# A change to a kernel

A Trainium2 kernel in raw Bass. Each change is traced through the code before it is run; then its result is given, and at the end why.

## The inputs

From the reference program:

~~~python
D_MODEL = 1024
BATCH = 1
SEQ = 256
DEPTH = 2
HEAD_DIM = 64
DIL_PAIRS = ((128, 1), (512, 4), (2048, 16))
N_DIL_GROUPS = len(DIL_PAIRS)
DIL_HEADS_PER_GROUP = 4
DIL_HEADS = N_DIL_GROUPS * DIL_HEADS_PER_GROUP
SB_HEADS = 4
DIL_WIDTH = DIL_HEADS * HEAD_DIM
SB_WIDTH = SB_HEADS * HEAD_DIM
DIL_OUT_WIDTH = DIL_HEADS_PER_GROUP * HEAD_DIM
N_BRANCHES = 2
IN_COLS = 3 * DIL_WIDTH + 3 * SB_WIDTH + N_BRANCHES * D_MODEL
D_FF = 2816
CONV_WIDTH = 3
ROPE_THETA = 500000.0
ROPE_DIM = HEAD_DIM // 4
Q_BLOCK = 128
NORM_EPS = 1e-5
MAX_POS_OFFSET = 4096
MASK_VALUE = -1e30
CHUNK = 64
N_MEM = 256
EPS = 1e-6
NEG_INF = -1e30
H_A = 8
DH_A = 64
D_LAT = 128
H_IDX = 8
DH_IDX = 64
TOPK_MAX = 256
H_B = 4
DH_B = 64
H_C = 16
H_C_KV = 2
G_C = H_C // H_C_KV
DH_C = 64
WINDOW = 128
WIN_CHUNKS = WINDOW // CHUNK
BAND = (WIN_CHUNKS + 1) * CHUNK
H_X = 4
DH_X = 64
D_FF_2 = 4 * D_MODEL
N_BUCKETS = 32
MAX_DIST = 1024
H_BIAS = H_A + H_B + H_C
N_EVEN = (DEPTH + 1) // 2
N_ODD = DEPTH // 2
def setup_inputs(seed=0):
    out = dict(first_inputs(seed))
    for name, value in second_inputs(seed + 1).items():
        if name != "x":
            out[name + "_2"] = value
    return out
def setup_inputs(seed=0):
    import zlib
    import numpy as np
    out = dict(_drawn_inputs(seed))
    spreads = {}
    factors = {'od_sinks_2': 8.0}
    for name, (base, spread) in spreads.items():
        noise = np.random.default_rng([zlib.crc32(name.encode()), seed]).standard_normal(out[name].shape)
        drawn = base * np.exp(spread * noise) if base else spread * noise
        out[name] = __import__('jax').numpy.asarray(drawn.astype(out[name].dtype))
    for name, factor in factors.items():
        out[name] = (out[name] * factor).astype(out[name].dtype)
    return out
~~~

## The kernel

This version passes the check below. Parts that the changes do not touch are left out, as marked.

~~~python
from contextlib import ExitStack
import concourse.bass as bass
import numpy as np
from concourse import mybir
F32 = mybir.dt.float32
F32R = mybir.dt.float32r
BF16 = mybir.dt.bfloat16
I32 = mybir.dt.int32
ALU = mybir.AluOpType
ACT = mybir.ActivationFunctionType
AX = mybir.AxisListType
P = 128
TT = 2
# ... lines 14 to 16 left out
DEPTH = 2
# ... lines 18 to 68 left out
RAW = 3
# ... lines 70 to 106 left out
class Plan:
    def __init__(self):
        self.chunks = []
        self.jobs = {}
        self.landed = []
        self.slot_total = [0] * RAW
# ... lines 113 to 115 left out
    def job(self, key, pieces):
        ids = []
        for kc, n, srcs in pieces:
            s = len(self.chunks) % RAW
# ... lines 120 to 123 left out
        self.jobs[key] = ids
# ... lines 125 to 129 left out
def build_network(nc, a, out):
    plan = Plan()
# ... lines 132 to 175 left out
    for l in range(DEPTH):
# ... lines 177 to 200 left out
        for tt in range(TT):
            plan.group(("ox", l, tt), "split")
        plan.job(("wo", l), tall(a["xa_wo_2"][l], 0, 2))
        for tt in range(TT):
            for g in range(4):
                plan.group(("xm", l, tt, g), "split")
        def w1(b):
            plan.job(("w1", l, b), [(KD, MB, [(0, MB, rows(a["mlp_w1_2"][l], 0, KD, MB * b, MB))])])
        w1(0)
        w1(1)
        for b in range(NMB):
            if b + 2 < NMB:
                w1(b + 2)
# ... lines 214 to 219 left out
    for l in range(DEPTH):
        norms += [("x2 alone", l)] * (l == 0) + [("x2", l)] + ([("ckv", l)] if l % 2 == 0 else [])
        norms += [("y2", l), ("xx", l), ("yx", l), ("yx second", l), ("xm", l)]
        norms += [("mem", l + 1)] * (l + 1 < DEPTH) + [("ym", l)]
    NORM = {k: i for i, k in enumerate(norms)}
# ... lines 225 to 233 left out
    with ExitStack() as ctx:
# ... lines 235 to 239 left out
        raw = sb("raw", [P, RAW, CH])
# ... lines 241 to 256 left out
        ss = sb("ss", [P, len(norms), 4])
        rstd = sb("rstd", [P, len(norms), 4])
# ... lines 259 to 302 left out
        landed = [sem(f"landed{i}") for i in range(RAW)]
# ... lines 304 to 489 left out
        stages = []
        for l in range(DEPTH):
            stages.append((("dil", l), dilated_units()))
        for l in range(DEPTH):
            if l % 2 == 0:
                heads = even_heads() + dsa_heads()
            else:
                heads = odd_heads()
            us = [head_unit(qt, *h) for j in range(0, len(heads), 2) for qt in range(TT) for h in heads[j:j + 2]]
            stages.append((("even" if l % 2 == 0 else "odd", l), us))
            stages.append((("cross", l), [head_unit(qt, *h) for qt in range(TT) for h in cross_heads()]))
        first_unit, n_units = {}, 0
        units_of = {}
        for k, us in stages:
            for d in us:
                d["wide"] = us[-1]["w"] > SEQ
                d["deep"] = k[0] == "cross"
                d["joint"] = k[0] == "even" and d["slot"] < 2 * HB
                d["columns"] = k[0] == "odd"
            first_unit[k], units_of[k] = n_units, us
            n_units += len(us)
        copied_by = []
        n_copies = {"dve": 0, "act": 0}
        for k, us in stages:
            for i, d in enumerate(us):
                if d["wide"]:
                    eng = ("dve", "act")[i % 2] if i < len(us) - 1 else "dve"
                elif k[0] == "even":
                    eng = "act" if d["joint"] or d["qt"] else "dve"
                else:
                    eng = (("dve", "dve", "dve", "act") if d["deep"] else ("act", "dve", "dve", "dve"))[i // 2 % 4]
# ... lines 521 to 527 stand in the diff
            else:
                eng.wait_ge(lo_done, m + 1 - sum(k < m for k in low_by_pool))
        def wait_copied(eng, u):
            by, n = copied_by[u]
            eng.wait_ge(at_yd if by == "dve" else at_ya, n)
        x_after, total = {}, 0
        for key in [k for l in range(DEPTH) for k in (("mix", l), ("ffn", l))] + [("final", 0)] + \
                [k for l in range(DEPTH) for k in (("y2", l), ("yx", l), ("ym", l))]:
            total += 2 * TT if key[0] in ("yx", "final") else 3 if key[0] in ("y2", "ym") else 2
            x_after[key] = total
        def x_count(what, l=0):
            return x_after[what, l]
        by_columns = [k for l in range(DEPTH) for k in (("pa", l), ("down", l, NFB - 1))]
        by_columns += [("w2", l, NMB - 1) for l in range(DEPTH)]
        def wait_product(eng, key, tt, c=1):
            if c == 0 and key in by_columns:
                eng.wait_ge(cols_out, TT * by_columns.index(key) + tt + 1)
            else:
                eng.wait_ge(pe_out, 4 * plan.jobs[key][-1] + 3 + tt)
        def wait_cross_out(eng, l, tt, c):
            if tt == c == 1:
                eng.wait_ge(pe_out, 4 * plan.jobs["wo", l][0] + 4)
            else:
                eng.wait_ge(wo_out, 3 * l + 2 * tt + c + 1)
        def gate_bank(c, tt):
            return ((7, 6), (5, 4), (7, 5), (7, 7))[c][tt]
        def gates_taken(l, c, tt):
            return TT * (NGC * l + c) + tt + 1
        def heads_split(i, last):
            return {4: 15, 5: 15, 6: 15, 7: last}.get(i, 10 + i)
        def wait_turned(eng, n, f=1):
# ... lines 559 to 656 left out
        def group_ready(eng, key):
            eng.wait_ge(pe_grp, plan.groups[key] + 1)
        @block.sync
        def _(sp):
            sp.dma_start(ident, a["cst"][:, C_ID:C_ID + P]).then_inc(ident_in, 16)
            x_src = a["x"][0].rearrange("(t p) d -> p t d", p=P)
            first = plan.chunks[0][2][0][2]
            kh, h = KD // 4, HALF
            sp.dma_start(raw[:, 0, 0:512], first[:, 0, :]).then_inc(first_block_in, 16)
            sp.dma_start(x[:, :, 256:512], x_src[:, :, 256:512]).then_inc(x_mid_in, 16)
            sp.dma_start(raw[:, 0, 512:h], first[:, 1, :]).then_inc(first_half_in, 16)
            sp.dma_start(raw[:, 0, h:CH].rearrange("p (k n) -> p k n", k=kh), first[:, kh:2 * kh, :]).then_inc(landed[0], 16)
            sp.dma_start(x[:, :, 512:D], x_src[:, :, 512:D]).then_inc(x_rest_in, 16)
            second = plan.chunks[1][2][0][2]
            sp.dma_start(raw[:, 1, 0:h].rearrange("p (k n) -> p k n", k=kh), second[:, 0:kh, :]).then_inc(second_half_in, 16)
            sp.dma_start(raw[:, 1, h:CH].rearrange("p (k n) -> p k n", k=kh), second[:, kh:2 * kh, :]).then_inc(landed[1], 16)
            for n in range(2, NCH):
                kc, cols, srcs = plan.chunks[n]
                if n == RAW:
                    sp.dma_start(cst[:, P:], a["cst"][:, P:C_ONE]).then_inc(cst_in, 16)
                    sp.dma_start(sum_rows, a["cst"][:, C_ONE:]).then_inc(rows_in, 16)
                    sp.dma_start(conv_rows[0:6, :], a["conv_w"].rearrange("l i d -> (l i) d")).then_inc(rows_in, 16)
                    sp.dma_start(conv_rows[6:8, :], a["conv_b"]).then_inc(rows_in, 16)
                    sp.dma_start(work[0:NBUCKET, 3840:3840 + NBIAS], a["rel_bias_table_2"]).then_inc(rows_in, 16)
                    sp.dma_start(gain_rows[0:2, :], a["norm_ffn"]).then_inc(rows_in, 16)
                    sp.dma_start(gain_rows[2:14, :], a["norm_g_2"].rearrange("l i d -> (l i) d")).then_inc(rows_in, 16)
                    sp.dma_start(gain_rows[14:16, :], a["xa_mem_norm_2"]).then_inc(rows_in, 16)
                    sp.dma_start(gain_rows[16:17, :], a["norm_final"].unsqueeze(0)).then_inc(rows_in, 16)
                    sp.dma_start(pos_i[:], a["positions"].rearrange("a (t p) -> p (a t)", p=P),
                                 allow_slow_non_contiguous=True).then_inc(pos_in, 16)
                if n >= RAW:
                    sp.wait_ge(hi_done, 2 * (n - RAW + 1))
                    wait_lo(sp, 2 * (n - RAW) + 1)
                dst = raw[:, n % RAW, 0:kc * cols].rearrange("p (k n) -> p k n", k=kc)
                for c0, w, src in srcs:
                    sp.dma_start(dst[:, :, c0:c0 + w], src).then_inc(landed[n % RAW], 16)
            out_dst = out[0].rearrange("(t p) d -> p t d", p=P)
            n_ym = x_count("ym", DEPTH - 1)
            sp.wait_ge(x_ready, n_ym - 2)
            sp.dma_start(out_dst[:, 0, :], x[:, 0, :]).then_inc(stored, 16)
            for c in range(2):
                sp.wait_ge(x_ready, n_ym - 1 + c)
                sp.dma_start(out_dst[:, 1, 512 * c:512 * c + 512], x[:, 1, 512 * c:512 * c + 512]).then_inc(stored, 16)
            sp.wait_ge(stored, 48)
        @block.gpsimd
        def _(pool):
            nc.gpsimd.memset(small[:, 0, :], -0.5).then_inc(power_set, 1)
            pool.wait_ge(power_set, 1)
            n_ss, n_mean = [0], [0]
            def root(key, n_sums, mean=False, src=None, dst=None):
                i = NORM[key]
                n_ss[0] += n_sums
                if mean:
                    n_mean[0] += 1
                    pool.wait_ge(mean_ready, n_mean[0])
                else:
                    pool.wait_ge(ss_ready, n_ss[0])
                src = ss[:, i, 0:TT] if src is None else src
                dst = rstd[:, i, 0:TT] if dst is None else dst
                nc.gpsimd.tensor_tensor(dst, src, small[:, 0, 0:src.shape[-1]], ALU.pow).then_inc(rstd_ready, 1)
            def split_low(m):
                n, h = divmod(m, 2)
                kc, cols, _ = plan.chunks[n]
                w = kc // 2 * cols
                pool.wait_ge(hi_done, m + 1)
                if m >= HL:
                    pool.wait_ge(pe_out, 2 * (m - HL + 1))
                nc.gpsimd.tensor_tensor(wlo[:, m % HL, 0:w], raw[:, n % RAW, h * w:h * w + w],
                                        whi[:, m % HL, 0:w].bitcast(F32), ALU.subtract).then_inc(lo_pool, 1)
# ... lines 726 to 737 left out
            for l in range(DEPTH):
                root(("x1", l), 2)
# ... lines 740 to 751 left out
                root(("xf", l), 2)
# ... lines 753 to 767 left out
            root(("mem", 0), 2)
            root(("final",), 2, True)
# ... lines 770 to 776 left out
            root(("x2 alone", 0), 2)
            pool.wait_ge(rstd_ready, rs_count["x2 alone", 0])
            nc.gpsimd.tensor_tensor(rstd[:, NORM["x2", 0], 0:TT], rstd[:, NORM["x2 alone", 0], 0:TT], rstd[:, NORM["final",], 0:TT],
# ... lines 780 to 782 left out
            for l in range(DEPTH):
                if l > 0:
                    pool.wait_ge(x_ready, x_count("ym", l - 1))
                    pool.dma_start(gain_b[:], a["norm_g_2"][l, 1].partition_broadcast(P)).then_inc(gainb_in, 16)
                    root(("x2", l), 2)
                if l % 2 == 0:
                    root(("ckv", l), 2)
                    parts = [[o_nat[:, qt, c0:c0 + 512].rearrange("p (h d) -> p h d", d=P) for c0 in (512, 0)] for qt in range(TT)]
                    for qt, (o, t) in enumerate(parts):
                        pool.wait_ge(diff_taken, TT * (l // 2) + qt + 1)
                        nc.gpsimd.tensor_tensor(t, o, o, ALU.mult).then_inc(diff_sq, 1)
                    for qt, (o, t) in enumerate(parts):
                        n = TT * (l // 2) + qt + 1
                        total, r = small[:, 2 + qt, 0:HB], small[:, 4 + qt, 0:HB]
                        pool.wait_ge(diff_sum, n)
                        nc.gpsimd.tensor_tensor(r, total, small[:, 0, 0:HB], ALU.pow).then_inc(diff_step, 1)
                        pool.wait_ge(diff_step, n)
                        nc.gpsimd.tensor_tensor(o, o, r.unsqueeze(2).to_broadcast([P, HB, P]), ALU.mult).then_inc(diff_ready, 1)
                else:
                    n_odd = HG * (l // 2)
                    def spread_weights(g):
                        pool.wait_ge(weights_ready, 2 * (l // 2) + g // 2 + 1)
                        if g >= 2:
                            pool.wait_ge(pe_grp, plan.groups["o2", l, g - 2] + 1)
                        nc.gpsimd.tensor_copy(odd_spread(g).rearrange("p (t h d) -> p t h d", t=TT, h=HG),
                                              rden[:, :, HG * g:HG * g + HG].unsqueeze(3).to_broadcast([P, TT, HG, HD])).then_inc(shares_spread, 1)
                    spread_weights(0)
                    spread_weights(1)
                    for g in range(2):
                        blk = slice(2 * g, 2 * g + 2)
                        pool.wait_ge(heads_hi, n_odd + g + 1)
                        nc.gpsimd.tensor_tensor(mlo[:, blk, :], two(odd_heads_at(g)), mhi[:, blk, :].bitcast(F32), ALU.subtract).then_inc(heads_lo, 1)
                    spread_weights(2)
                    spread_weights(3)
                for k, key in enumerate(("y2", "yx", "ym")):
                    if key == "ym" and l + 1 < DEPTH:
                        pool.dma_start(o_nat[:], a["mem_2"][0].rearrange("(t p) d -> p t d", p=P)).then_inc(mem_in, 16)
                        for i in range(BAND_LOADS):
                            pool.wait_ge(m_lo, NMB * l + i + 4)
# ... lines 822 to 827 stand in the diff
                    elif key == "ym" and l == DEPTH - 1:
                        i = NORM[key, l]
                        for tt in range(TT):
                            root((key, l), 2, True, ss[:, i, tt:tt + 1], rstd[:, i, tt:tt + 1])
                        break
                    else:
                        root((key, l), 4, True)
                    pool.wait_ge(x_ready, x_count(key, l))
                    if k < 2:
                        pool.dma_start(gain_b[:], a["norm_g_2"][l, 3 + 2 * k].partition_broadcast(P)).then_inc(gainb_in, 16)
                        if key == "yx":
                            for h in range(2):
                                split_low(2 * plan.jobs["w1", l, 1][0] + h)
                        root((("xx", "xm")[k], l), 2, k == 0)
        @block.tensor
        def _(pe):
            def half_chunk(n, h, hi, lo, k0, outs, first, final, stream=None, at=(0, 0), middle=None):
                kc, cols, _ = plan.chunks[n]
                kh, m = kc // 2, 2 * n + h
                if stream:
                    place = stream["place"]((k0 + (h + 1) * kh - 1) // 2)
                    stream["need"](place)
                wait_lo(pe, m)
                wh = whi[:, m % HL, 0:kh * cols].rearrange("p (k n) -> p k n", k=kh)
                wl = wlo[:, m % HL, 0:kh * cols].rearrange("p (k n) -> p k n", k=kh)
                for tt in range(TT):
                    rows_ = slice(tt * P, tt * P + P)
                    for k in range(kh):
                        kx = k0 + h * kh + k
                        for c0, w, bank in outs[tt]:
                            o = ps[:, bank, at[tt]:at[tt] + w]
# ... lines 859 to 899 left out
            def spread_row(key, l):
                pe.wait_ge(rstd_ready, rs_count[key, l])
                for tt in range(TT):
                    i = NORM[key, l]
                    mm = nc.tensor.transpose(ps[:, 0, tt * P:tt * P + P], rstd[:, i, tt:tt + 1].to_broadcast([P, P]), ident)
# ... lines 905 to 915 left out
            def column_chunk(n, hi, lo, k0, bank, first, inside=None, last=None):
                for c in range(2):
                    for h in range(2):
# ... lines 919 to 922 left out
                        for tt in range(TT):
# ... lines 924 to 930 left out
                            elif h == 1:
# ... lines 932 to 936 left out
            def tile_chunk(n, hi, lo, k0, bank):
                for tt in range(TT):
                    for c in range(2):
                        o = ps[:, bank(tt, c), :]
                        for h in range(2):
# ... lines 942 to 952 left out
                            elif h == 1:
# ... lines 954 to 986 left out
            def stream(tag, l, src, ready, gs=(0, 1, 2, 3), spares=(0, 0, 0), ahead=2, each=False):
                turned, waited = [0], [0]
                def turn_to(i):
                    while turned[0] <= min(i, 3):
# ... lines 991 to 995 left out
                        elif t % 2 == 0:
# ... lines 997 to 1012 left out
            def attention_steps(key):
                us, u0 = units_of[key], first_unit[key]
                wide_units = us[-1]["w"] > SEQ
                def scores(i):
# ... lines 1017 to 1020 left out
                    elif pair[0][1]["columns"]:
                        pe.wait_ge(at_t, u0 + max(i - 2, 0))
                    elif u0 + i:
# ... lines 1024 to 1169 left out
            for l in range(DEPTH):
# ... lines 1171 to 1182 left out
                def gate_tiles(f):
# ... lines 1184 to 1188 left out
                    for q in (2 * part, 2 * part + 1):
# ... lines 1190 to 1200 left out
                        elif q == 3:
# ... lines 1202 to 1316 left out
            for l in range(DEPTH):
# ... lines 1318 to 1331 left out
                def even_group(k):
# ... lines 1333 to 1336 left out
                    elif k[0] == "ki":
                        pe.wait_ge(kdup_ready, 1)
                        turn_blocks(key, [kdup[:, tt * P:tt * P + P] for tt in range(TT)])
                    elif k[0] == "ck":
                        pe.wait_ge(c_ready, 2)
                        turn_blocks(key, [proj[:, tt, 512:640] for tt in range(TT)])
                    elif k[0] == "qkb":
                        pe.wait_ge(ev_act, evs_act2(l, "in2", (2, 3, 3, 4)[k[1]]))
                        turn_blocks(key, blocks_of(1224 + 2 * P * k[1]))
                    elif k[0] == "qa":
                        pe.wait_ge(ev_act, evs_act2(l, "in2", 0))
                        turn_blocks(key, blocks_of(2 * P * k[1]))
                    elif k[0] == "uk":
                        pe.wait_ge(small_w_in, 32)
                        turn_blocks(key, [uk_nat[:, b, :] for b in range(4)])
                    elif k[0] == "idx":
# ... lines 1353 to 1363 left out
                    elif k[0] == "ka":
# ... lines 1365 to 1466 left out
                def query(tt, gs):
                    n = plan.jobs["wq", l][0]
                    for g in gs:
                        m = 2 * n + g // 2
                        if tt == 0:
                            if g % 2 == 0:
                                wait_lo(pe, m)
                            sxx["need"](g)
                        wh, wl = (w[:, m % HL, :].rearrange("p (k n) -> p k n", k=KD // 2) for w in (whi, wlo))
                        o = ps[:, 6 + tt, 0:SEQ]
                        rows_ = slice(tt * P, tt * P + P)
                        for k in (2 * g, 2 * g + 1):
                            nc.tensor.matmul(o, mhi[:, k, rows_], wh[:, k % 4, :], start=k == 0, stop=False)
                            m0 = nc.tensor.matmul(o, mhi[:, k, rows_], wl[:, k % 4, :], start=False, stop=False)
                            m1 = nc.tensor.matmul(o, mlo[:, k, rows_], wh[:, k % 4, :], start=False, stop=k == KD - 1)
                        if tt == 0:
                            sxx["turn_to"](g + 2)
                            if g == 3:
                                m1.then_inc(q_out, 1)
                        elif g % 2:
                            m0.then_inc(pe_out, 1)
                            m1.then_inc(pe_out, 1)
# ... lines 1489 to 1491 left out
                def cross_out(tt, c):
                    n = plan.jobs["wo", l][0]
                    o = ps[:, yxb(tt, c), :]
                    for h in range(2):
# ... lines 1496 to 1506 left out
                        elif h == 1:
# ... lines 1508 to 1511 left out
                def first_up():
                    def turn_to(tt, g):
                        pe.wait_ge(x_ready, x_count("yx", l) - 3 + 2 * tt + g // 2)
                        turn_blocks(("xm", l, tt, g), [x[:, tt, (2 * g + b) * P:(2 * g + b + 1) * P] for b in range(2)])
                    def weights(step, g):
                        m = 2 * plan.jobs["w1", l, step][0] + g // 2
# ... lines 1518 to 1540 left out
                        turn_to(0, g)
                    spare(2, 7)
                    high(0, 0, 0)
                    high(1, 0, 0, (0,))
                    turn_to(0, 3)
                    high(0, 0, 1)
                    high(1, 0, 0, (1,))
                    high(1, 0, 1)
                    high(0, 0, 2)
                    turn_to(1, 0)
                    high(1, 0, 2)
                    high(0, 0, 3)
                    turn_to(1, 1)
                    high(1, 0, 3)
                    for g in range(4):
                        high(0, 1, g)
                        if g < 2:
                            turn_to(1, g + 2)
                        low_weights(0, g)
                        high(1, 1, g)
                    for g in range(4):
                        low_weights(1, g)
                query(0, range(4))
                pe.wait_ge(ev_act, evs_act2(l, "k"))
                turn_blocks(("qkx", l, 0), [kvn[:, tt, b * P:(b + 1) * P] for b in range(2) for tt in range(TT)])
                query(1, (0, 1))
                turn_query(0)
                query(1, (2,))
                pe.wait_ge(grp_dve, plan.by_number[plan.groups["qkx", l, 0]][2])
                pe.wait_ge(grp_act, plan.by_number[plan.groups["qkx", l, 1]][1])
                scores, turn, values = attention_steps(("cross", l))
# ... lines 1572 to 1579 stand in the diff
                scores(4)
                scores(6)
                both_of(turn, 1)
                both_of(values, 0)
                both_of(turn, 2)
                both_of(values, 1)
                both_of(turn, 3)
                both_of(values, 2)
                turn_cross(0)
                both_of(values, 3)
                pe.wait_ge(grp_dve, plan.by_number[plan.groups["ox", l, 0]][2])
                cross_out(0, 0)
                turn_cross(1)
                cross_out(0, 1)
                pe.wait_ge(grp_dve, plan.by_number[plan.groups["ox", l, 1]][2])
                cross_out(1, 0)
                cross_out(1, 1)
                first_up()
                spread_row("xm", l)
                for b in range(NMB):
                    if b + 2 < NMB:
                        pe.wait_ge(m_sum, NMB * l + b + 1)
                        turned_chunk(plan.jobs["w1", l, b + 2][0], step_bank(b + 2))
                    pe.wait_ge(m_lo, NMB * l + b + 1)
                    if b == NMB - 2 and l + 1 < DEPTH:
                        pe.wait_ge(m_sum, NMB * (l + 1))
                        sm = memory_stream(l + 1)
                        sm["turn_to"](1)
                    if b == NMB - 1 and l + 1 < DEPTH:
                        sm["turn_to"](3)
                    tall_job(("w2", l, b), mhi, mlo, 2 * (b % 4), lambda tt, c: yb(tt, c), b == 0, b == NMB - 1)
        @block.scalar
        def _(act):
# ... lines 1613 to 1618 left out
            def split_half(m_last):
                while n_split[0] <= min(m_last, 2 * NCH - 1):
                    m = n_split[0]
                    n, h = divmod(m, 2)
                    kc, cols, _ = plan.chunks[n]
                    w = kc // 2 * cols
                    if m == 0:
                        act.wait_ge(first_half_in, 16)
                        nc.scalar.copy(whi[:, 0, 512:w], raw[:, 0, 512:w]).then_inc(hi_done, 1)
                        n_split[0] += 1
                        continue
                    elif m == 2:
                        act.wait_ge(second_half_in, 16)
                    elif h == 0 or m in (1, 3):
                        act.wait_ge(landed[n % RAW], plan.landed[n])
                    if m >= HL:
                        act.wait_ge(pe_out, 2 * (m - HL + 1))
                    nc.scalar.copy(whi[:, m % HL, 0:w], raw[:, n % RAW, h * w:h * w + w]).then_inc(hi_done, 1)
                    n_split[0] += 1
# ... lines 1638 to 1641 left out
            def scaled(key, norm, dst, n, banks, func=ACT.Copy, signal=ev_act):
                act.wait_ge(rstd_ready, rs_count[norm])
                for tt in range(TT):
                    product(key, tt)
                    nc.scalar.activation(dst(tt), ps[:, banks[tt], 0:n], func, scale=rstd[:, NORM[norm], tt:tt + 1]).then_inc(signal, 1)
            def stream_hi(tag, l, hi, row=None, gs=range(4), col=None):
                for g in gs:
# ... lines 1649 to 1653 left out
                    elif row is None:
# ... lines 1655 to 1710 left out
            def memory_product(l, which, bank):
# ... lines 1712 to 1714 left out
                for tt in range(TT):
                    nc.scalar.activation(kvn[:, tt, c0:c0 + 256], ps[:, bank, 256 * tt:256 * tt + 256], ACT.Copy,
                                         scale=rstd[:, NORM["mem", l], tt:tt + 1]).then_inc(ev_act, 1)
# ... lines 1718 to 1733 left out
            for l in range(DEPTH):
# ... lines 1735 to 1816 left out
                if l == DEPTH - 1:
                    memory_hi(0, n0)
                    act.wait_ge(x_ready, x_count("ffn", l))
                    nc.scalar.activation(junk2[:, D:], x[:, 1, :], ACT.Square, scale=D ** -0.5, accum_out=ss[:, NORM["final",], 1:2]).then_inc(ss_ready, 1)
# ... lines 1821 to 1824 left out
            def squares(job, key, l, banks=yb, cs=(0, 1), tiles=range(TT)):
                i = NORM[key, l]
                for c in cs:
                    for tt in tiles:
                        product(job(c), tt, c)
                        nc.scalar.activation(junk_act[:, 2 * c + tt, :], ps[:, banks(tt, c), :], ACT.Square, scale=D ** -0.5,
                                             accum_out=ss[:, i, 2 * c + tt:2 * c + tt + 1]).then_inc(ss_ready, 1)
            for l in range(DEPTH):
# ... lines 1833 to 1848 left out
                def even_take(k):
# ... lines 1850 to 1860 left out
                    elif k[0] == "qi":
                        take(key, blocks(qiT, 2 * k[1]))
                    elif k[0] == "ki":
                        take(key, kicT[:, 0, :], cols=SEQ)
                    elif k[0] == "ck":
                        take(key, kicT[:, 1, :], cols=SEQ)
                    elif k[0] == "qkb":
                        take(key, blocks(qT, 2 * k[1]), scale=-SCALE if k[1] < 2 else 1.0)
                    elif k[0] == "qa":
                        take(key, blocks(qT, 8 + 2 * k[1]), scale=-SCALE)
                    elif k[0] == "uk":
                        take(key, blocks(ukT, 0, 4))
                    elif k[0] == "ka":
# ... lines 1874 to 1934 left out
                        if i == 32:
                            sink_share(1)
                        if i == 34:
                            heads_high(1)
                    split_half(n0 + 1)
                    attention(("odd", l), each=odd_between)
                    take_heads(3)
                    heads_high(2)
                    heads_high(3)
                    split_half(n0 + 4)
                g0, g1, g2, g3 = O2_GROUPS[l % 2]
                n0 = 2 * plan.jobs["out2", l, 0][0]
                if even:
                    split_half(n0)
                    stream_hi("o2", l, mhi, gs=(g1,), col=sub_col)
                    split_half(n0 + 2)
                    stream_hi("o2", l, mhi, gs=(g2,))
                    split_half(n0 + 4)
                    stream_hi("o2", l, mhi, gs=(g3,))
                split_half(n0 + 7)
                squares(lambda c: ("out2", l, c), "y2", l, y2b, (0,))
                split_half(n0 + 10)
                squares(lambda c: ("out2", l, c), "y2", l, y2b, (1,))
                split_half(n0 + 11)
                stream_hi("xx", l, mhi, row=gain_row["xx", l], gs=(0, 1, 2))
                stream_hi("xx", l, mhi, row=gain_row["xx", l], gs=(3,))
                act.wait_ge(x_ready, x_count("y2", l))
                nc.scalar.activation(junk_act[:, 0:2, :].rearrange("p i n -> p (i n)"), x[:, 1, :], ACT.Square, scale=D ** -0.5,
                                     accum_out=ss[:, NORM["xx", l], 1:2]).then_inc(ss_ready, 1)
                memory_product(l, "k", 2)
                split_half(n0 + 12)
# ... lines 1966 to 1976 stand in the diff
                    act.wait_ge(at_t, u + 1)
                    act.wait_ge(at_x, u - 3)
                    s = d["slot"]
                    nc.scalar.activation(step_of(1536, u, d), scores_of(u, d), ACT.Exp, scale=-1.0,
                                         bias=low[:, d["qt"], s:s + 1], accum_out=den[:, d["qt"], s:s + 1]).then_inc(at_e, 1)
                split_half(n0 + 14)
                act.wait_ge(at_x, u0 + 8)
                act.wait_ge(at_o, u0 + 2)
                nc.scalar.copy(values_of(u0 + 6, us[6], True), turned_pair(u0 + 6, us[6])).then_inc(at_ya, 1)
                def cross_hi(tt):
                    key = ("ox", l, tt)
                    group_ready(act, key)
                    nc.scalar.copy(mhi[:, 0:2, tt * P:tt * P + P], ps[:, bank_of(key), 0:SEQ].rearrange("p (b n) -> p b n", b=2)).then_inc(grp_act, 1)
                def cross_square(tt, c):
                    wait_cross_out(act, l, tt, c)
                    at = 2 * c + tt
                    nc.scalar.activation(junk_act[:, at, :], ps[:, yxb(tt, c), :], ACT.Square, scale=D ** -0.5,
                                         accum_out=ss[:, NORM["yx", l], at:at + 1]).then_inc(ss_ready, 1)
                def up_hi(tt, g):
                    key, row = ("xm", l, tt, g), gain_row["xm", l]
                    group_ready(act, key)
                    for b in range(2):
                        ins = nc.scalar.activation(ahi[:, 2 * g + b, tt * P:tt * P + P], ps[:, bank_of(key), b * P:b * P + P], ACT.Copy,
                                                   scale=gains[:, 2 * g + b, row:row + 1])
                    ins.then_inc(grp_act, 1)
                cross_hi(0)
                split_half(n0 + 15)
                cross_hi(1)
                cross_square(0, 0)
                cross_square(0, 1)
                cross_square(1, 0)
# ... lines 2008 to 2016 left out
                for b in range(NMB):
                    g, m = NMB * l + b, 2 * plan.jobs["w1", l, b][0]
# ... lines 2019 to 2039 left out
        def _(dve):
# ... lines 2041 to 2051 left out
            def split_half(m_last):
                while n_split[0] <= min(m_last, 2 * NCH - 1):
                    m = n_split[0]
                    if m in low_by_pool:
                        n_split[0] += 1
                        continue
                    n, h = divmod(m, 2)
                    kc, cols, _ = plan.chunks[n]
                    w = kc // 2 * cols
                    dve.wait_ge(hi_done, m + 1)
                    if m == 0:
                        nc.vector.tensor_tensor(wlo[:, 0, 512:w], raw[:, 0, 512:w], whi[:, 0, 512:w].bitcast(F32), ALU.subtract).then_inc(lo_done, 1)
                        n_split[0] += 1
                        continue
                    nc.vector.tensor_tensor(wlo[:, m % HL, 0:w], raw[:, n % RAW, h * w:h * w + w],
                                            whi[:, m % HL, 0:w].bitcast(F32), ALU.subtract).then_inc(lo_done, 1)
                    n_split[0] += 1
# ... lines 2069 to 2076 left out
            def stream_lo(tag, l, hi, lo, row=None, gs=range(4), col=None):
                for g in gs:
# ... lines 2079 to 2085 left out
                    elif row is None:
# ... lines 2087 to 2101 left out
            def squares(key, src, width, tiles=range(TT), junk=junk):
                i = NORM[key]
                for tt in tiles:
                    if n_sq[0]:
                        dve.wait_ge(ss_ready, n_sq[0])
                    nc.vector.tensor_tensor_reduce(out=junk[:, 0:width], in0=src(tt), in1=src(tt), scale=1.0 / width, scalar=eps_of(key), op0=ALU.mult,
                                                   op1=ALU.add, accum_out=ss[:, i, tt:tt + 1]).then_inc(ss_ready, 1)
# ... lines 2109 to 2163 left out
            def norm_out(key, first, n, dst, ended, sums=True, outputs=True):
# ... lines 2165 to 2172 left out
                elif sums:
# ... lines 2174 to 2211 left out
            for l in range(DEPTH):
# ... lines 2213 to 2234 left out
                def gate_out(c, tiles=range(TT)):
                    at = slice(GC * c, GC * (c + 1))
                    for tt in tiles:
# ... lines 2238 to 2241 left out
                        nc.vector.scalar_tensor_tensor(out=gates[:, tt, at], in0=ps[:, gate_bank(c, tt), :],
                                                       scalar=rstd[:, NORM["x1", l], tt:tt + 1], in1=gate_bias[:, at],
# ... lines 2244 to 2430 left out
                for c in range(2):
                    for tt in range(TT):
                        product(("down", l, NFB - 1), tt, c)
                        xs = x[:, tt, 512 * c:512 * c + 512]
                        ins = nc.vector.scalar_tensor_tensor(out=xs, in0=ps[:, yb(tt, c), :], scalar=rstd[:, NORM["xf", l], tt:tt + 1],
# ... lines 2436 to 2443 left out
            t = ss[:, NORM["final",], 1:2]
            nc.vector.tensor_scalar(t, t, EPS1, None, ALU.add).then_inc(mean_ready, 1)
            split_half(n0 + 4)
            def finish_first_block(tiles):
                for tt in tiles:
                    for c in range(2):
                        cs = slice(512 * c, 512 * c + 512)
                        nc.vector.scalar_tensor_tensor(out=x[:, tt, cs], in0=x[:, tt, cs], scalar=rstd[:, NORM["final",], tt:tt + 1],
                                                       in1=gain_b[:, cs], op0=ALU.mult, op1=ALU.mult).then_inc(x_ready, 1)
            n_gain = [1]
            def add_normed(key, l, jobs, mid=None, banks=yb, before_second=None):
# ... lines 2455 to 2462 left out
                def add(cs):
                    for tt in range(TT):
                        ins = nc.vector.scalar_tensor_tensor(out=x[:, tt, cs], in0=ystep[:, tt, cs], scalar=rstd[:, NORM[key, l], tt:tt + 1],
# ... lines 2466 to 2472 left out
                i = NORM[key, l]
                dve.wait_ge(ss_ready, n_sq[0])
                nc.vector.scalar_tensor_tensor(out=ss[:, i, 0:TT], in0=ss[:, i, 0:TT], scalar=EPS2, in1=ss[:, i, TT:2 * TT],
# ... lines 2476 to 2485 left out
            def last_tiles(key, l, job):
                n_gain[0] += 1
                n_sq[0] += 4
                i = NORM[key, l]
# ... lines 2490 to 2495 left out
                def mean(tt):
                    dve.wait_ge(ss_ready, n_sq[0] - 2 + 2 * tt)
                    total = ss[:, i, tt:tt + 1]
                    nc.vector.scalar_tensor_tensor(out=total, in0=total, scalar=EPS2, in1=ss[:, i, TT + tt:TT + tt + 1],
                                                   op0=ALU.add, op1=ALU.add).then_inc(mean_ready, 1)
                def add(tt, cs):
                    return nc.vector.scalar_tensor_tensor(out=x[:, tt, cs], in0=ystep[:, tt, cs], scalar=rstd[:, i, tt:tt + 1],
# ... lines 2503 to 2517 left out
            for l in range(DEPTH):
# ... lines 2519 to 2552 left out
                def latent_out():
                    dve.wait_ge(misc_in, 16 * 4)
                    dve.wait_ge(rstd_ready, rs_count["ckv", l])
                    for tt in range(TT):
                        c = proj[:, tt, 512:640]
                        nc.vector.scalar_tensor_tensor(out=c, in0=c, scalar=rstd[:, NORM["ckv", l], tt:tt + 1], in1=akv,
# ... lines 2559 to 2706 left out
                    n0 = 2 * plan.jobs["out2", l, 0][0]
                    split_half(n0)
                    attention(("odd", l), each=odd_between)
                g0, g1, g2, g3 = O2_GROUPS[l % 2]
                n0 = 2 * plan.jobs["out2", l, 0][0]
                if even:
                    stream_lo("o2", l, mhi, mlo, gs=(g1,), col=sub_col)
                    for qt in range(TT):
                        norm_out(("even", l), 4 * HB + 2 * qt, HA, heads_of(o_nat, qt, 0, HA), 4 * HB + 2 * HA)
                    split_half(n0 + 2)
                    stream_lo("o2", l, mhi, mlo, gs=(g2,))
                    split_half(n0 + 4)
                    stream_lo("o2", l, mhi, mlo, gs=(g3,))
                else:
                    for g in (2, 3):
                        scale_heads(g)
                    for g in (2, 3):
                        heads_low(g)
                    split_half(n0 + 4)
                split_half(n0 + 7)
                def before_second():
                    split_half(n0 + 10)
                add_normed("y2", l, [("out2", l, 0), ("out2", l, 1)], None, y2b, before_second)
                stream_lo("xx", l, mhi, mlo, row=gain_row["xx", l], gs=(0,))
                split_half(n0 + 11)
                stream_lo("xx", l, mhi, mlo, row=gain_row["xx", l], gs=(1, 2, 3))
                squares(("xx", l), lambda tt: x[:, tt, :], D, (0,))
                n_sq[0] += 1
                dve.wait_ge(ss_ready, n_sq[0])
                t = ss[:, NORM["xx", l], 1:2]
                nc.vector.tensor_scalar(t, t, EPS2, None, ALU.add).then_inc(mean_ready, 1)
# ... lines 2738 to 2744 stand in the diff
                    dve.wait_ge(at_s, u + 2)
                    nc.vector.tensor_reduce(low[:, d["qt"], d["slot"]:d["slot"] + 2], scores_pair(u), AX.X, ALU.min).then_inc(at_t, 2)
                def copied(p):
                    u, d = u0 + 2 * p, us[2 * p]
                    dve.wait_ge(at_x, u + 2)
                    dve.wait_ge(at_o, u - 4)
                    nc.vector.tensor_copy(values_of(u, d, True), turned_pair(u, d)).then_inc(at_yd, 1)
                def query_out():
# ... lines 2753 to 2758 stand in the diff
                                            ALU.mult).then_inc(grp_dve, 1)
                def cross_lo(tt):
                    key = ("ox", l, tt)
                    hi_ready(key)
                    at = slice(tt * P, tt * P + P)
                    nc.vector.tensor_tensor(mlo[:, 0:2, at], group_bank(key)[:, 0:SEQ].rearrange("p (b n) -> p b n", b=2),
                                            mhi[:, 0:2, at].bitcast(F32), ALU.subtract).then_inc(grp_dve, 1)
                n_gain[0] += 1
                first_square = n_sq[0]
                n_sq[0] += 4
                norm = NORM["yx", l]
                def gain(tt, c):
                    wait_cross_out(dve, l, tt, c)
                    dve.wait_ge(ss_ready, first_square + 2 * tt + c + 1)
                    cs = slice(512 * c, 512 * c + 512)
                    return mark(nc.vector.tensor_tensor(ystep[:, tt, cs], ps[:, yxb(tt, c), :], gain_b[:, cs], ALU.mult))
                def mean(tt):
                    dve.wait_ge(ss_ready, first_square + 2 * tt + 2)
                    nc.vector.scalar_tensor_tensor(out=ss[:, norm, tt:tt + 1], in0=ss[:, norm, tt:tt + 1], scalar=EPS2,
                                                   in1=ss[:, norm, TT + tt:TT + tt + 1], op0=ALU.add, op1=ALU.add).then_inc(mean_ready, 1)
                def add(tt, c):
                    cs = slice(512 * c, 512 * c + 512)
                    nc.vector.scalar_tensor_tensor(out=x[:, tt, cs], in0=ystep[:, tt, cs], scalar=rstd[:, norm, tt:tt + 1],
                                                   in1=x[:, tt, cs], op0=ALU.mult, op1=ALU.add).then_inc(x_ready, 1)
                def up_lo(tt, g):
                    key, row = ("xm", l, tt, g), gain_row["xm", l]
                    hi_ready(key)
                    for b in range(2):
                        ins = nc.vector.scalar_tensor_tensor(out=alo[:, 2 * g + b, tt * P:tt * P + P], in0=group_bank(key)[:, b * P:b * P + P],
                                                             scalar=gains[:, 2 * g + b, row:row + 1],
# ... lines 2789 to 2796 stand in the diff
                copied(1)
                copied(2)
                norm_out(("cross", l), 0, HX, heads_of(o_nat, 0, 0, HX), HX)
                split_half(n0 + 14)
                cross_lo(0)
                norm_out(("cross", l), HX, HX, heads_of(o_nat, 1, 0, HX), TT * HX)
                split_half(n0 + 15)
                cross_lo(1)
                dve.wait_ge(gainb_in, 16 * n_gain[0])
                gain(0, 0)
                mean(0)
                n = gain(0, 1)
                dve.wait_ge(rstd_ready, rs_count["yx", l])
                after(n)
                add(0, 0)
                add(0, 1)
                gain(1, 0)
                up_lo(0, 0)
                mean(1)
                n = gain(1, 1)
                for g in (1, 2, 3):
                    up_lo(0, g)
                    if g > 1:
                        if g == 2:
                            dve.wait_ge(rstd_ready, rs_count["yx second", l])
                            after(n)
                        add(1, g - 2)
                for g in range(4):
                    up_lo(1, g)
                split_half(n0 + 17)
                dve.wait_ge(x_ready, x_count("yx", l))
                squares(("xm", l), lambda tt: x[:, tt, :], D)
                split_half(n0 + 18)
                for b in range(NMB):
                    g, n = NMB * l + b, plan.jobs["w1", l, b][0]
# ... lines 2832 to 2877 left out
~~~

## The check

Each version is built for the chip and then run in the instruction-level simulator with its race detector on. The run must end, and the outputs must be finite and agree with the reference within bounds. A version can fail by a data race, a semaphore race, a deadlock, NaN or inf, wrong values, a read of memory that it has not written, or a refusal by the build. The simulator fills memory that was never written with NaN and refuses most reads of bytes that still belong to an earlier tile.

## Change 1, to the kernel above

~~~diff
--- before.py
+++ after.py
@@ -521,7 +521,8 @@
                 n_copies[eng] += d["wide"] or i % 2 == 0
                 copied_by.append((eng, n_copies[eng]))
         n_joint = 2 * HB * TT // 2
-        low_by_pool = sorted([2 * plan.jobs["w1", l, 1][0] + h for l in range(DEPTH) for h in range(2)])
+        low_by_pool = sorted([2 * plan.jobs["w1", l, 1][0] + h for l in range(DEPTH) for h in range(2)] +
+                             [2 * plan.jobs["wo", l][0] + 1 for l in range(DEPTH)])
         def wait_lo(eng, m):
             if m in low_by_pool:
                 eng.wait_ge(lo_pool, low_by_pool.index(m) + 1)
@@ -822,6 +823,11 @@
                             band_load(HA + HB, HC, i)
                         root(("mem", l + 1), 2)
                     if key == "yx":
+                        i = NORM[key, l]
+                        for tt in range(TT):
+                            root((key, l), 2, True, ss[:, i, tt:tt + 1], rstd[:, i, tt:tt + 1])
+                    elif key == "yx":
+                        split_low(2 * plan.jobs["wo", l][0] + 1)
                         i = NORM[key, l]
                         for tt in range(TT):
                             root((key, l), 2, True, ss[:, i, tt:tt + 1], rstd[:, i, tt:tt + 1])
@@ -1572,8 +1578,8 @@
                 def both_of(step, p):
                     step(2 * p)
                 scores(0)
+                query(1, (3,))
                 scores(2)
-                query(1, (3,))
                 turn_query(1)
                 both_of(turn, 0)
                 pe.wait_ge(grp_dve, plan.by_number[plan.groups["qkx", l, 2]][2])
@@ -1966,11 +1972,11 @@
                 act.wait_ge(rstd_ready, rs_count["xx", l])
                 act.wait_ge(q_out, l + 1)
                 nc.scalar.activation(proj[:, 0, 0:256], ps[:, 6, 0:256], ACT.Copy, scale=rstd[:, NORM["xx", l], 0:1]).then_inc(q0_ready, 1)
-                split_half(n0 + 13)
                 key = ("qkx", l, 1)
                 group_ready(act, key)
                 nc.scalar.activation(qT[:, 0:2, 0:P], ps[:, bank_of(key), 0:SEQ].rearrange("p (b n) -> p b n", b=2), ACT.Copy,
                                      scale=-SCALE).then_inc(grp_act, 1)
+                split_half(n0 + 13)
                 us, u0 = units_of["cross", l], first_unit["cross", l]
                 for i, d in enumerate(us):
                     u = u0 + i
@@ -2738,7 +2744,7 @@
                 key = ("qkx", l, 0)
                 group_ready(dve, key)
                 nc.vector.tensor_copy(blocks(qT, 2), group_bank(key)).then_inc(grp_dve, 1)
-                split_half(n0 + 13)
+                split_half(n0 + 12)
                 us, u0 = units_of["cross", l], first_unit["cross", l]
                 def lows(p):
                     u, d = u0 + 2 * p, us[2 * p]
@@ -2753,6 +2759,7 @@
                     dve.wait_ge(rstd_ready, rs_count["xx", l])
                     wait_turned(dve, plan.jobs["wq", l][0])
                     nc.vector.tensor_scalar(proj[:, 1, 0:256], ps[:, 7, 0:256], rstd[:, NORM["xx", l], 1:2], None, ALU.mult).then_inc(q1_ready, 1)
+                def query_turned():
                     key = ("qkx", l, 2)
                     group_ready(dve, key)
                     nc.vector.tensor_scalar(qT[:, 0:2, P:SEQ], group_bank(key)[:, 0:SEQ].rearrange("p (b n) -> p b n", b=2), -SCALE, None,
@@ -2789,8 +2796,9 @@
                                                              in1=ahi[:, 2 * g + b, tt * P:tt * P + P].bitcast(F32), op0=ALU.mult, op1=ALU.subtract)
                     ins.then_inc(grp_dve, 1)
                 lows(0)
+                query_out()
                 lows(1)
-                query_out()
+                query_turned()
                 copied(0)
                 lows(2)
                 lows(3)
~~~

### Trace

1. Hunks in order.
 - Hunk 1: `low_by_pool` gains `2 * plan.jobs["wo", l][0] + 1` for both layers. This touches `wait_lo`, semaphores `lo_pool` and `lo_done`, and buffer `wlo`.
 - Hunk 2: in the Pool loop, a new `elif key == "yx"` holding `split_low(...)` is placed after an `if key == "yx"`.
 - Hunk 3: PE issues `query(1, (3,))` before `scores(2)` (bank 7, `pe_out`).
 - Hunk 4: Act issues `split_half(n0 + 13)` after the `qT` copy.
 - Hunk 5: DVE stops at `split_half(n0 + 12)`.
 - Hunks 6 and 7: `query_out` is split into `query_out` and `query_turned`, with `lows(1)` between them.

2. The new index list. Write W0, W1 for the wo chunks and V0, V1 for the chunks of ("w1", l, 1). The job order in a layer is wo, w1(0), w1(1), w1(2). So the sorted list is [2W0+1, 2V0, 2V0+1, 2W1+1, 2V1, 2V1+1], six entries. `wait_lo` for a member asks for `lo_pool >= index + 1`: 1 for 2W0+1, 2 and 3 for V0, 4 for 2W1+1, 5 and 6 for V1. The old thresholds were 1, 2 and 3, 4.

3. Who computes the low half of 2W0+1 now? DVE `split_half` reaches it and takes `if m in low_by_pool: n_split[0] += 1; continue`, so there is no write of `wlo` and no `lo_done`. The subtraction `sum(k < m for k in low_by_pool)` keeps the `lo_done` targets consistent with that skip. The duty passes to Pool.

4. Does Pool run it? For key "y2", `if key == "yx"` is false, `elif key == "yx"` is false, and the else branch runs `root`. For key "yx", the first test is true, so the two roots run and the whole `elif` chain is skipped. For "ym" both tests are false. The second branch tests the same unchanged variable, so no value of `key` reaches it. `split_low(2W+1)` is traced zero times in both layers.

5. Total `lo_pool` increments from the printed code: only `split_low(2 * plan.jobs["w1", l, 1][0] + h)` for h = 0, 1, giving two per layer and four in all. A threshold of 5 or 6 can never be met. Could the omitted Pool lines 726 to 737, 740 to 751, 753 to 767, 770 to 776 or 780 to 782 supply the others? They precede the second block; the passing version's list held exactly four members, all served by the printed yx step, so they hold no increment for wo.

6. First stop in layer 0. `cross_out` multiplies the wo halves h = 0, 1; its waiting lines are left out. If it waits through `wait_lo` on 2W0+1, it needs `lo_pool >= 1`. Pool reaches its first `split_low` only after `root(("yx", 0), 2, True, ...)`, which waits `mean_ready`, and `pool.wait_ge(x_ready, x_count(key, l))`. DVE `mean(0)` waits for squares from Act's `cross_square`, which starts with `wait_cross_out`, i.e. `wo_out` or `pe_out` raised by cross_out. That closes the cycle: PE waits on Pool, Pool on DVE, DVE on Act, Act on PE.

7. Does the verdict depend on those unseen lines? The sync queue gives a printed check. Before loading chunk n it runs `wait_lo(sp, 2 * (n - RAW) + 1)`. At n = W0+3 that asks `lo_pool >= 1`, stuck until Pool gets past the yx step. Even if layer 0 slipped through, at n = V1+3 it asks `lo_pool >= 6` against a maximum of 4. Chunks for the later w1 and w2 blocks follow V1, so this n exists. The load never issues and the final store, later on the same queue, never runs. The hang is certain either way.

8. PE reorder. `query(1, (3,))` at tt = 1 has no new wait and writes bank 7, then increments `pe_out` twice. DVE's `query_out` waits `wait_turned(dve, plan.jobs["wq", l][0])`, and its input no longer sits behind `scores(2)`. `lows(0)` needs `scores(0)`, issued earlier, and `lows(1)` waits `at_s`. No cycle appears here. `q1_ready` still precedes `turn_query(1)`.

9. `query_turned` keeps `group_ready` before writing `qT[:, 0:2, P:SEQ]`, and PE still waits on `grp_dve` for ("qkx", l, 2). Its group comes from `turn_query(1)`, after `scores(2)`; `lows(1)` needs only `scores(2)`. Consistent.

10. Act's move of `split_half(n0 + 13)` delays `hi_done` but stays ahead of the attention activations; its inputs do not depend on them. DVE's stop at n0+12 is followed later by `split_half(n0 + 14)`, which skips pool members. No fault arises here by itself.

11. Weighing. The dead `elif` leaves the wo low half without a producer while the waits count it. PE most likely stops in layer 0's `cross_out`, and the sync queue cannot finish in any case. The forecast is a deadlock, before any value can be compared.

Verdict before the run: it deadlocks (chance of passing: 2 in 100).

### Result

The version deadlocked.

~~~text
DeadlockException: Deadlock detected!
simulate(): machine quiescent with 21 timeline(s) still parked — deadlock:
  Core 0: DVE waits for ACT, ACT waits for PE, PE waits for PL, PL waits for DVE.
  Core 0: DVE is stuck at I-13656 (TensorTensor,
~~~

## Trying a fix

Step 4 found this fault: the second `"yx"` branch is dead, so `split_low` for wo never runs. The message's ring of DVE, ACT, PE and PL is step 6's cycle; its text is cut after I-13656 (TensorTensor. The live branch must issue that half before its roots.

~~~diff
--- before.py
+++ after.py
@@ -824,8 +824,4 @@
                         root(("mem", l + 1), 2)
                     if key == "yx":
-                        i = NORM[key, l]
-                        for tt in range(TT):
-                            root((key, l), 2, True, ss[:, i, tt:tt + 1], rstd[:, i, tt:tt + 1])
-                    elif key == "yx":
                         split_low(2 * plan.jobs["wo", l][0] + 1)
                         i = NORM[key, l]
~~~

Pool then makes six `lo_pool` increments, in the order of the six entries. The new split follows `root` for xx and precedes the yx means, so it needs only `hi_done` and earlier `pe_out` counts, and the ring opens. The risk lies in left-out waits: `cross_out` may wait only for the second half and so miss DVE's first, and the moved query may meet a bank conflict. Passing looks likely. Chance of passing: 85 in 100.

The patched version failed with a data race.

~~~text
RaceCondition: Single-core race (core 0)
WRITE(raw) without proper synchronization with prior op READ(raw) which is DVE instruction #971, but this WRITE is only synchronized with DVE instructions through #969. The current op is SDMA packets on HWDGE queue of SP (qSPDynamicHW) engines 0,1,2,3,4,5,6,7,8,9,10,11,12,13,14,15 (#156 on engine 0).
Prior Instruction I-13624 : DVE TensorTensor wait:S[hi_done]>=275 out=[dt.float32r@wlo_set+2048:[[4096, 128], [1, 1024]]] in=[dt.float32@raw_set+4096:[[6144, 128], [1, 1024]], dt.float32@whi_set+2048:[[4096, 128], [1, 1024]]] op=AluOpType.subtract  update:S[lo_done]++1
[cut]
~~~

### A second try, on top of the first

The ring is gone: the first fault is cured, and another that it hid shows. SP's DMA writes `raw` while DVE instruction #971, I-13624, may still read it; SP has synchronized only through #969. That TensorTensor waits `hi_done` for 275, so it is half 274, the even half of chunk 137: `raw` offset 4096 is slot 137 % 3 = 2, and `wlo` offset 2048 is slot 274 % 4 = 2. The refill runs `wait_lo(sp, 2 * (n - RAW) + 1)`. A DVE wait for the odd half also covered the even one. The added `low_by_pool` entry turns wo's odd wait into `lo_pool`, which does not order DVE's read of wo's even half; chunk 137 is likely wo in layer 0. The rest of the message is cut. SP must wait for both halves, in both layers; the loader is the place that reuses `raw`.

~~~diff
--- before.py
+++ after.py
@@ -688,4 +688,5 @@
                 if n >= RAW:
                     sp.wait_ge(hi_done, 2 * (n - RAW + 1))
+                    wait_lo(sp, 2 * (n - RAW))
                     wait_lo(sp, 2 * (n - RAW) + 1)
                 dst = raw[:, n % RAW, 0:kc * cols].rearrange("p (k n) -> p k n", k=kc)
~~~

For wo the even wait resolves to `lo_done` and the odd one to `lo_pool`, so both readers of `raw` finish before the refill; for w1's second job both are `lo_pool`. Elsewhere the extra wait is a lower count raised by the same queue, so it adds no cycle. The risk is a left-out reader, mainly `cross_out`, that relies on one wait for both wo halves, or a bank conflict from the moved query. Neither is indicated so far. Chance of passing: 84 in 100.

The patched version passed the check.

The passing run confirms that both faults are cured, with the six-entry `low_by_pool` kept and no part of the change given up. For chunks whose halves share one engine the added wait is redundant. Try 1's "is step 6's cycle" holds for the engines only: `mean(0)` is no TensorTensor. That chunk 137 is a wo chunk is an inference from the code: the added wait orders a new read for those chunks alone. Its layer is not printed. No run tested the reordering hunks alone, and the patched version was not run on a chip.

## Why change 1 failed

The rule comes from the code: a half listed in `low_by_pool` is skipped by DVE's `split_half`, and `wait_lo` then waits on `lo_pool`. Each entry therefore needs a `split_low` that is reached, in the order of the list. Before the change, the four entries matched four `lo_pool` increments.

The second rule is that a refill of `raw` must wait for every reader of the old chunk. A count raised by one engine's compute instructions covers the reads of that engine's earlier compute instructions. It covers another engine's reads only where the counting engine's own waits cover them, and Pool's waits up to `split_low` do not cover DVE's read of wo's even half. Before the change, DVE read both wo halves, so the `lo_done` count for the odd one covered the even one. Both halves of ("w1", l, 1) are Pool's, so one `lo_pool` count covers them as well. Only wo was split between the two engines.

A chip would hang on the first fault too: the Trainium skill's page "Debugging Trainium Hangs" names an unsatisfiable semaphore wait as a usual cause.

The trace in hindsight. Step 4 decided it, with step 5's count, and both hold. Step 6 named the right four engines, but took the DVE link through `cross_square` and `mean(0)`. The printed PE order puts `turn_cross(1)` after `cross_out(0, 0)`, so Act and DVE likely stop earlier, at `cross_hi(1)` and `cross_lo(1)`. The message confirms the link from PE to Pool, though it does not name `cross_out`.

Step 6 rested on left-out lines of `cross_out`, step 7's claim that chunk V1+3 exists rested on the unprinted `NMB`, and step 8's `q1_ready` order rested on `turn_query`.

Step 7 quoted the sync queue's wait but read it only for the hang. The trace missed that for chunk wo it covers Pool's half alone and leaves DVE's read of the even half unordered. The deadlock hid that race until the first try; the patched version orders both reads.

To carry over. When work on a half chunk moves to another engine through a list that both producer and waits consult, count the increments actually traced against the list's entries, and check that the branch holding the new producer can be reached. Then check each wait that let one half's count stand for both halves.
